# A change to a kernel

A Trainium2 kernel in raw Bass. Each change is traced through the code before it is run; then its result is given, and at the end why.

## The inputs

From the reference program:

~~~python
D_MODEL = 1024
BATCH = 1
SEQ = 1024
DEPTH = 1
DEC_BATCH = 1
DEC_SEQ = 32
PAST_LEN = 256
CHUNK = 64
Q_BLOCK = 128
N_HEADS = 8
QK_NOPE = 64
QK_ROPE = 32
V_HEAD = 64
KV_LORA = 256
Q_LORA = 768
D_ATTN = N_HEADS * V_HEAD
D_CONV = 512
CONV_W = 3
D_MIX = D_ATTN + D_CONV
D_IN_PROJ = Q_LORA + KV_LORA + QK_ROPE + 3 * D_CONV
D_FF = ((8 * D_MODEL + 3 * 256 - 1) // (3 * 256)) * 256
ROPE_THETA = 10000.0
EPS = 1e-6
SM_SCALE = (QK_NOPE + QK_ROPE) ** -0.5
kernel_name = "hybrid_mla_shortconv_streaming_step"
_drawn_inputs = setup_inputs
def setup_inputs(seed: int = 0) -> dict:
    key = jax.random.key(seed)
    ks = jax.random.split(key, 24)
    def nrm(k, shape, s):
        return jax.random.normal(k, shape, jnp.float32) * s
    return {
        "x_prompt": nrm(ks[0], (BATCH, SEQ, D_MODEL), 1.0),
        "x_sample": nrm(ks[1], (DEC_BATCH, DEC_SEQ, D_MODEL), 1.0),
        "c_prompt": nrm(ks[2], (BATCH, D_MODEL), 1.0),
        "c_sample": nrm(ks[3], (DEC_BATCH, D_MODEL), 1.0),
        "cache_kv_latent": nrm(ks[4], (DEPTH, DEC_BATCH, PAST_LEN, KV_LORA), 1.0),
        "cache_k_rope": nrm(ks[5], (DEPTH, DEC_BATCH, PAST_LEN, QK_ROPE), 1.0),
        "state_conv": nrm(ks[6], (DEPTH, DEC_BATCH, CONV_W - 1, D_CONV), 0.5),
        "w_ada": nrm(ks[7], (DEPTH, D_MODEL, 6 * D_MODEL), 0.5 * D_MODEL ** -0.5),
        "b_ada": nrm(ks[8], (DEPTH, 6 * D_MODEL), 0.02),
        "norm_mix_g": 1.0 + nrm(ks[9], (DEPTH, D_MODEL), 0.02),
        "w_in": nrm(ks[10], (DEPTH, D_MODEL, D_IN_PROJ), D_MODEL ** -0.5),
        "q_norm_g": 1.0 + nrm(ks[11], (DEPTH, Q_LORA), 0.02),
        "w_uq": nrm(ks[12], (DEPTH, Q_LORA, N_HEADS * (QK_NOPE + QK_ROPE)), Q_LORA ** -0.5),
        "kv_norm_g": 1.0 + nrm(ks[13], (DEPTH, KV_LORA), 0.02),
        "w_ukv": nrm(ks[14], (DEPTH, KV_LORA, N_HEADS * (QK_NOPE + V_HEAD)), KV_LORA ** -0.5),
        "conv_w": nrm(ks[15], (DEPTH, CONV_W, D_CONV), CONV_W ** -0.5),
        "conv_b": nrm(ks[16], (DEPTH, D_CONV), 0.02),
        "w_out": nrm(ks[17], (DEPTH, D_MIX, D_MODEL), D_MIX ** -0.5),
        "norm_ffn_g": 1.0 + nrm(ks[18], (DEPTH, D_MODEL), 0.02),
        "w_gate": nrm(ks[19], (DEPTH, D_MODEL, D_FF), D_MODEL ** -0.5),
        "w_up": nrm(ks[20], (DEPTH, D_MODEL, D_FF), D_MODEL ** -0.5),
        "w_down": nrm(ks[21], (DEPTH, D_FF, D_MODEL), D_FF ** -0.5),
        "final_norm_g": 1.0 + nrm(ks[22], (D_MODEL,), 0.02),
    }
def setup_inputs(seed=0):
    import zlib
    import numpy as np
    out = dict(_drawn_inputs(seed))
    spreads = {}
    factors = {'cache_kv_latent': 3.052,
     'cache_k_rope': 6.111,
     'state_conv': 3.357,
     'q_norm_g': 8.0,
     'w_uq': 2.837,
     'conv_b': 8.0,
     'norm_ffn_g': 8.0,
     'final_norm_g': 2.815}
    for name, (base, spread) in spreads.items():
        noise = np.random.default_rng([zlib.crc32(name.encode()), seed]).standard_normal(out[name].shape)
        drawn = base * np.exp(spread * noise) if base else spread * noise
        out[name] = __import__('jax').numpy.asarray(drawn.astype(out[name].dtype))
    for name, factor in factors.items():
        out[name] = (out[name] * factor).astype(out[name].dtype)
    return out
~~~

## The kernel

This version passes the check below. Parts that the changes do not touch are left out, as marked.

~~~python
from contextlib import ExitStack
import numpy as np
import concourse.bass as bass
from concourse import mybir
F32 = mybir.dt.float32
F32R = mybir.dt.float32r
ALU = mybir.AluOpType
ACT = mybir.ActivationFunctionType
AX_X = mybir.AxisListType.X
P = 128
D = 1024
KD = D // P
S = 1024
SD = 32
T = S + SD
# ... lines 16 to 19 left out
HEADS = 8
NOPE, ROPE, VH = 64, 32, 64
HALF = ROPE // 2
# ... lines 23 to 25 left out
NJ = DCONV // P
# ... lines 27 to 32 left out
SCALE = float(NOPE + ROPE) ** -0.5
# ... lines 34 to 40 left out
V_BADA, V_NMIX, V_QG, V_KVG, V_CW, V_CB, V_FFN, V_FIN, V_C, V_ST, V_END = (
    0, 48, 56, 62, 64, 76, 80, 88, 96, 112, 120)
SH1, SC1, G1, SH2, SC2, G2 = (8 * n for n in range(6))
# ... lines 44 to 49 left out
G_CONV = 1
# ... lines 51 to 57 left out
G_XB = G_NQ + 1
HT = T // 2
HQ = HT // 2
KH = KD // 2
# ... lines 62 to 65 left out
RING = 3
ENTRIES, PRODUCTS, KEPT_ACT, KEPT_DVE = 18, 22, 7, 15
# ... lines 68 to 79 left out
MAX_BANK = (6, 6, 6, 6, 6, 7, 7, 6, 7)
MAX_SLOTS = {(0, 0): (0,), (0, 1): (1,), (1, 0): (2,), (1, 1): (3,), (2, 0): (4, 5, 6), (2, 1): (7, 8)}
TURN_SLOT = (3, 0)
ROWS = (5, 6, 7, 8, 4, 3, 2, 1, 0)
LATE_SPLIT = 256
LATE_FINISH = (2, 4, 6, 8, 10, 12)
# ... lines 86 to 97 stand in the diff
    return [c == w and k in range(a, b) for w, a, b in ADA_LOADS].index(True)
def key_tile(v):
    return (v * P, P) if v < 10 else (S + PAST, SD)
def value_bank(v):
    return (v + NCH) % 6
def build(nc, x_prompt, x_sample, c_prompt, c_sample, cache_kv_latent, cache_k_rope, state_conv,
# ... lines 104 to 107 left out
    with ctx:
        U = T * 4
        start = nc.sbuf_base
        ctx.enter_context(nc.sbuf_tensor("arena", [P, ARENA // 4], F32))
        def at(name, shape, dt, off):
            size = 4 * int(np.prod(shape[1:]))
            assert off % 32 == 0 and off + size <= ARENA, (name, off, size)
            return nc.alloc_sbuf_tensor_at(name, shape, dt, offset=ARENA0 + off)
        ARENA0 = -(-start // 32) * 32
        X = at("X", [P, KD, T], F32, 0)
        RAW = at("RAW", [P, 2, KD * P], F32, 8 * U)
        WH = at("WH", [P, 2, KD * P], F32R, 8 * U + 8192)
        WL = at("WL", [P, 2, KD * P], F32R, 8 * U + 16384)
        o = 8 * U + 24576
        COS = at("COS", [P, T], F32, o)
        SIN = at("SIN", [P, T], F32, o + U)
        IDENT = at("IDENT", [P, P], F32, o + 2 * U)
        ONES = at("ONES", [P, P], F32, o + 2 * U + 512)
        VEC = at("VEC", [P, P], F32, o + 2 * U + 1024)
        CS = at("CS", [P, KD, 32], F32, 8 * U + 24576 + 4096)
        MOD = at("MOD", [P, 48, 2], F32, o + 2 * U + 1600)
        A1 = at("A1", [P, 2, KD], F32, o + 2 * U + 1984)
# ... lines 130 to 135 left out
        MS = at("MS", [P, UNITS + 7], F32, o + 2 * U + 2304)
        RT = at("RT", [P, UNITS + 7], F32, o + 2 * U + 2368)
        ZERO = RT[:, UNITS + 6:UNITS + 7]
        EPSC = RT[:, UNITS + 5:UNITS + 6]
        B = o + 2 * U + 2432
        HH = at("HH", [P, KD, T], F32R, B)
# ... lines 142 to 153 stand in the diff
        GG = at("GG", [P, T + 4], F32, B + 26 * U + 4256)
        ADA = at("ADA", [P, 2, KD, 2 * P], F32, B + 28 * U + 4256)
        ACC = at("ACC", [P, 2, 2, 2 * P], F32, 8 * U + 24576)
        SEL = at("SEL", [P, 4, P], F32, B + 28 * U + 20640)
        MSUM = at("MSUM", [P, 16, 16], F32, ARENA - 1024)
        SEL2 = at("SEL2", [P, 2], F32, 8 * U + 24576 + 8192)
        FULL = [at(f"FULL{n}", [P, T], F32, B + 24 * U + (0, 4256)[n]) for n in range(2)]
# ... lines 161 to 181 left out
        WQRH = [at("WQRH0", [P, KQ, HEADS * HALF], F32R, 6 * U), at("WQRH1", [P, KQ, HEADS * HALF], F32R, B + 44032)]
        WQRL = [at("WQRL0", [P, KQ, HEADS * HALF], F32R, 6 * U + 3072),
                at("WQRL1", [P, KQ, HEADS * HALF], F32R, B + 44032 + 3072)]
        WQNH = at("WQNH", [P, NJ, KQ, 2 * NOPE], F32R, B + 44032 + 6144)
        WQNL = [at(f"WQNL{j}", [P, KQ, 2 * NOPE], F32R, (B + 27136, 6 * U)[j // 2] + 3072 * (j % 2)) for j in range(NJ)]
# ... lines 187 to 195 left out
        SUMS = [at("SUMS0", [P, T], F32, B + 12416), at("SUMS1", [P, T], F32, B + 24 * U)]
        PSM = at("PSM", [P, 2, 3 * SD], F32, B + 16640)
        o = B + 24 * U + 5248
        QF = at("QF", [P, T], F32, o)
# ... lines 200 to 230 left out
        EH = at("EH", [P, RING, KH * P], F32R, 8 * U + 12288)
        EL = at("EL", [P, RING, KH * P], F32R, 8 * U + 18432)
# ... lines 233 to 239 left out
        PS = ctx.enter_context(nc.psum_tensor("PS", [P, 8, 512], F32))
# ... lines 241 to 257 left out
        ada_row_full = sem("ada_row_full")
        ada_row_kept = sem("ada_row_kept")
        ada_turned = sem("ada_turned")
# ... lines 261 to 264 left out
        mod_kept = sem("mod_kept")
        scales_ready = sem("scales_ready")
        w_hi = sem("w_hi")
        w_lo = sem("w_lo")
# ... lines 269 to 273 left out
        h_scaled = sem("h_scaled")
        h_full_dve = sem("h_full_dve")
        h_full_act = sem("h_full_act")
        h_hi = sem("h_hi")
        h_lo = sem("h_lo")
# ... lines 279 to 366 left out
        ada0_loaded = [sem(f"ada0_loaded{n}") for n in range(len(ADA_LOADS))]
# ... lines 368 to 375 left out
        wada = w_ada[0].rearrange("(k p) m -> p k m", p=P)
# ... lines 377 to 445 left out
        def _(sp):
            sp.dma_start(IDENT[:], c_ident).then_inc(ident_loaded, 16)
            for n, (a, b) in enumerate(X_LOADS):
                c = min(b, KD)
                sp.dma_start(XR[:, a:c], x_prompt[0, a * P:c * P, :].rearrange("(u p) d -> p u d", p=P))\
                    .then_inc(x_loaded[n], 16)
# ... lines 452 to 461 stand in the diff
            sp.wait_ge(vec_full, 1)
            def load_ada(n, col):
                sp.dma_start(ADA[:, n % 2], wada[:, :, bass.ds(col, 2 * P)]).then_inc(ada_loaded[n % 2], 16)
            def load_slot(s, src, k=KD, dyn=0):
                sp.wait_ge(w_lo, 2 * dyn + (s + 1))
                sp.dma_start(raw(s, k), src).then_inc(raw_loaded[s % 2], 16)
# ... lines 468 to 480 left out
            sp.wait_ge(w_lo, S_KR + 1)
            for q, done in ((0, kr_half_loaded), (1, raw_loaded[S_KR % 2])):
                sp.dma_start(raw(S_KR)[:, :, 32 * q:32 * q + HALF],
                             win[:, :, C_KR + q * HALF:C_KR + (q + 1) * HALF]).then_inc(done, 16)
# ... lines 485 to 487 left out
            for n in range(KQ):
                load_slot(S_CQ + n, win[:, :, n * P:(n + 1) * P])
                if n == 0:
# ... lines 491 to 494 left out
                    sp.wait_ge(ada_turned, 6)
# ... lines 496 to 567 left out
            def load_half(s, src, k, freed, i=0):
                if freed:
                    sp.wait_ge(entry_lo, ENTRIES * i + freed)
                sp.dma_start(weight_half(s).rearrange("p (k m) -> p k m", k=k), src).then_inc(half_loaded[s % RING], 16)
# ... lines 572 to 590 left out
            for p, n in enumerate(ROWS):
                sp.wait_ge(rows_kept, UNITS + p + 1)
                dst = y_prompt[0, n * P:(n + 1) * P, :] if n < KD else y_sample[0]
                sp.dma_start(dst, ORW[0:P if n < KD else SD, p % 4]).then_inc(y_stored[p % 4], 16)
# ... lines 595 to 600 left out
        def _(pe):
# ... lines 602 to 614 left out
            def gather_sums(bank, first, end):
# ... lines 616 to 621 left out
                mm.then_inc(ada_turned, 1)
            def begin_slot(s, dyn=0):
                pe.wait_ge(w_lo, 2 * dyn + (s + 3))
            def begin_group(g, dyn=0):
                pe.wait_ge(ps_free[g % 2], dyn + (g // 2 + 1))
# ... lines 627 to 641 left out
            def cut(pair, first=0):
                return [{k: buf[:, first + k, :] for k in range(buf.shape[1] - first)} for buf in pair]
            def weights_of(s, k=KD, m=0):
                return [{n: w[:, n, m * P:(m + 1) * P] for n in range(k)} for w in hi_lo(s, k)]
            def total(g, ss, tiles_summed):
                pe.wait_ge(summed, tiles_summed)
                begin_group(g)
# ... lines 649 to 652 left out
            def token_totals(bank, col, ss, tiles_summed):
                pe.wait_ge(summed, tiles_summed)
                for n in range(UNITS):
                    r = P if n < KD else SD
                    mm = pe.matmul(PS[0:r, bank, col + n:col + n + 1], ss[:, n * P:n * P + r], ONES[:, 0:1],
                                   start=True, stop=True)
                mm.then_inc(totals_ready, 1)
            def spread(g, norm):
                pe.wait_ge(tok_rstd, norm)
                begin_group(g)
                for n in range(UNITS):
                    r = P if n < KD else SD
                    mm = pe.matmul(PS[:, NCH * (g % 2) + n // 4, (n % 4) * P:(n % 4) * P + r],
                                   RT[0:r, n:n + 1].broadcast_to([r, P]), IDENT[0:r, 0:r], start=True, stop=True)
                mm.then_inc(ps_full[g % 2], 1)
            def ada_row(c, q):
# ... lines 669 to 675 stand in the diff
            def turn_row(n, c):
                pe.wait_ge(ada_row_kept, n + 1)
                for m in range(4):
                    mm = pe.matmul(PS[:, 6, 2 * (4 * c + m):2 * (4 * c + m) + 2], AROW[:, m * P:(m + 1) * P], SEL2[:],
# ... lines 680 to 716 stand in the diff
                begin_group(G_CONV + n, 3 * i)
                product(G_CONV + n, weights_of(n), h, range(KD))
            for n in range(2, 6):
                conv_group(n)
            with pe.Fori(1, 2) as i:
                for n in range(6):
                    conv_group(n, i)
            y = cut((YH, YL))
            begin_slot(S_COUT)
            for m in range(2):
                begin_group(G_COUT + m)
# ... lines 728 to 735 left out
            for n in range(1, 4):
                begin_slot(S_COUT + n)
                for m in range(2):
                    g = G_COUT + 2 * n + m
                    begin_group(g)
                    product(g, weights_of(S_COUT + n, NJ, m), y, range(NJ))
            for n in range(KKV):
                begin_slot(S_CKV + n)
# ... lines 744 to 831 left out
            def score_maxima(h, slot):
                for n in MAX_SLOTS.get(slot, ()):
# ... lines 834 to 840 left out
                    if t < KD:
                        for c in range(0, P * (t + 1), 512):
                            w = min(512, P * (t + 1) - c)
                            bank = MAX_BANK[n] + c // 512
# ... lines 845 to 940 left out
            def ao_step(g, k, first, last):
                t, m = divmod(g, KD)
                wh, wl = (ao_weights(m, part)[:, k * P:(k + 1) * P] for part in range(2))
# ... lines 944 to 986 left out
            def block_step(s, e, operand, k, first, last, ends):
                wh, wl = EH[:, e % RING, k * P:(k + 1) * P], EL[:, e % RING, k * P:(k + 1) * P]
# ... lines 989 to 1058 left out
            def last_down():
                i = NG - 1
                done = KEPT_DVE * i + 4
                pe.wait_ge(a_split, 2 * i + 2)
                for m in range(KD):
                    if m % 2 == 0:
                        pe.wait_ge(entry_lo, ENTRIES * i + (9 + m // 2))
                    pe.wait_ge(kept_dve, done - 4 if m == 0 else done - 3 if m == 1 else done - 1 if m == 2 else done + m - 3)
# ... lines 1067 to 1079 left out
                for j in range(2 * KD):
                    last, m = divmod(j, KD)
                    lo, hi = ((LATE_SPLIT, HT), (0, LATE_SPLIT))[last]
                    pe.wait_ge(kept_dve, done + 5 + j // 2 if j < 4 else done + 5 + j)
# ... lines 1084 to 1092 left out
                    if m % 2 == 1 and j < 2 * KD - 1:
                        if m == 1:
                            pe.wait_ge(kept_dve, done + KD * (last + 1))
                        turn(j // 2)
                pe.wait_ge(kept_dve, done + 3 * KD)
                for u in range(7, UNITS):
                    turn(u)
            def first_step(n, b, k):
                t, q = divmod(n, 4)
                wh, wl = (w[:, k * P:(k + 1) * P] for w in first_entry(2 * q + b))
# ... lines 1103 to 1142 left out
        def _(act):
            def split_hi(s, g, dyn=0, dyn_g=0):
                wait_loaded(act, s, dyn)
                wait_filled(act, g, dyn_g)
                act.activation(WH[:, s % 2, :], RAW[:, s % 2, :], ACT.Copy).then_inc(w_hi, 1)
            act.dma_start(VR[V_BADA:V_NMIX, :], b_ada[0].rearrange("(j p) -> j p", p=P)).then_inc(vec_loaded, 16)
            for row, src in ((V_NMIX, norm_mix_g[0]), (V_QG, q_norm_g[0]), (V_KVG, kv_norm_g[0]),
                             (V_CB, conv_b[0]), (V_FFN, norm_ffn_g[0]), (V_FIN, final_norm_g),
                             (V_C, c_prompt[0]), (V_C + KD, c_sample[0])):
                n = src.shape[0] // P
                act.dma_start(VR[row:row + n, :], src.rearrange("(j p) -> j p", p=P)).then_inc(vec_loaded, 16)
# ... lines 1154 to 1156 left out
            for n in range(UNITS):
# ... lines 1158 to 1165 left out
                if n == 5:
                    act.wait_ge(vec_ready, 1)
                    act.activation(CS[:, :, 0:2].rearrange("p k s -> p s k"),
                                   VEC[:, V_C:V_C + 2 * KD].rearrange("p (s k) -> p s k", s=2), ACT.Silu)\
                        .then_inc(cond_ready, 1)
            act.wait_ge(tok_var, 1)
            act.activation(MS[:, 0:UNITS], MS[:, 0:UNITS], ACT.Sqrt).then_inc(tok_dev, 1)
            def keep_row(n, c):
                act.wait_ge(ada_row_full, n + 1)
# ... lines 1175 to 1199 stand in the diff
            def root(ss, g):
                wait_kept(act, g)
                act.activation(ss[:], ss[:], ACT.Sqrt).then_inc(dev_ready, 1)
            def keep(g, dst, dyn=0):
                wait_filled(act, g, dyn)
                act.activation(in_chunks(dst), chunks(g), ACT.Copy).then_inc(ps_free[g % 2], 1)
            def begin_sums(n, dyn=0):
                act.wait_ge(ada_loaded[n % 2], 8 * dyn + 16 * (n // 2 + 1))
                act.wait_ge(acc_summed, dyn + (n + 1))
                for st in range(2):
                    act.activation(ACC[:, n % 2, st, :], ADA[:, n % 2, 0, :], ACT.Identity, bias=ZERO,
                                   scale=CS[:, 0, st:st + 1]).then_inc(acc_begun, 1)
            begin_sums(0)
            with act.Fori(0, 2) as i:
                for n in range(6):
                    j, q = divmod(n, 3)
                    begin_sums(n + 1, 6 * i)
                    split_hi(n + 2, G_CONV + n, 3 * i, 3 * i)
                    act.wait_ge((y_full, y_lo, y_full)[q], 2 * i + (j + 1))
                    keep(G_CONV + n, (UU[:, 0:T], CC[:], BB[:])[q], 3 * i)
# ... lines 1220 to 1222 left out
            for n in range(KKV):
                if n == 1:
# ... lines 1225 to 1227 left out
                    act.activation(hi_lo(S_KR)[0][:, :, 0:KRW], raw(S_KR)[:, :, 0:KRW], ACT.Copy)\
                        .then_inc(w_hi, 1)
# ... lines 1230 to 1244 left out
            def keep_rows(u):
                r, dst, kdst = (slice(0, P), lat_p, kr_p) if u < KD else (slice(0, SD), lat_s, kr_s)
# ... lines 1247 to 1255 left out
                act.dma_start(dst[0, 0, t, :], LO[r, u % 2]).then_inc(rows_stored[u % 2], 16)
# ... lines 1257 to 1299 left out
            def exponentials(h, i):
# ... lines 1301 to 1309 left out
                if i < KD:
                    nq = S - P * i
                    act.activation(PP[:, n % 2, 0:nq], PS[:, b:b + 2, :].rearrange("p b q -> p (b q)")[:, 0:nq], ACT.Exp,
                                   scale=SCALE).then_inc(exp_done, 1)
# ... lines 1314 to 1317 left out
            def keep_output(h, part):
# ... lines 1319 to 1321 left out
                src = PS[:, (4, 5, 4)[part], 0:t.stop - t.start]
# ... lines 1323 to 1326 left out
                act.activation(SUMS[j % 2][rows, t], src[VH * (1 - e):VH * (2 - e), :], ACT.Copy).then_inc(o_kept, 1)
# ... lines 1328 to 1345 left out
            def square(t, m):
                act.wait_ge(ao_kept, KD * t + m + 1)
                if m == 0:
                    dst = SS3[t][:]
                else:
                    dst = SQ3[:, m % 2, :]
                    if m >= 3 or t == 1:
                        act.wait_ge(summed, 7 + 7 * t + max(0, m - 2))
                act.activation(dst, X[:, m, t * HT:(t + 1) * HT], ACT.Square).then_inc(squared, 1)
# ... lines 1355 to 1372 left out
            def round_block(e, src, i=0):
                if e >= RING:
                    act.wait_ge(product_full, PRODUCTS * i + used_after(e - RING))
                dst = EH[:, e % RING, :]
                act.activation(dst if len(src.shape) == 2 else dst.rearrange("p (k c) -> p k c", k=2), src, ACT.Copy)\
# ... lines 1378 to 1393 left out
                    round_weights(n, ORDER[n], e, s, c, i)
            def modulate(src, m, t):
                act.wait_ge(n2_scaled, KD * t + m + 1)
                for st, c in ((0, slice(0, HT)),) if t == 0 else ((0, slice(0, S - HT)), (1, slice(S - HT, HT))):
                    ins = act.activation(src[:, c], src[:, c], ACT.Identity,
                                         bias=MOD[:, SH2 + m, st:st + 1], scale=A2[:, st, m:m + 1])
# ... lines 1400 to 1406 stand in the diff
                    token_root_half(2)
                for q in ((), (0,), (1, 2), (3, 4), (5, 6), (7,), (), ())[m]:
                    src = (N11, N21)[q // KH][:, q % KH, :]
                    modulate(src, q, 0)
                    act.wait_ge(n2_full, q + 1)
                    round_operand(("B11", "B21")[q // KH], q % KH, src)
# ... lines 1413 to 1465 left out
            def keep_product(dst, s, full, i=0):
                act.wait_ge(product_full, PRODUCTS * i + full)
                act.activation(dst, slot(s), ACT.Copy).then_inc(kept_act, 1)
# ... lines 1469 to 1530 left out
        def _(dve):
            dve.sem_inc(w_lo, 2)
# ... lines 1533 to 1543 left out
            for n in range(UNITS):
# ... lines 1545 to 1549 left out
                if n == 2:
                    dve.wait_ge(vec_full, 1)
                    dve.tensor_copy(VEC[:, 0:V_END], PS[:, 7, 0:V_END]).then_inc(vec_ready, 1)
            def add_square(ss, sq, sums, done=0):
                dve.wait_ge(squared, sums)
                dve.wait_ge(summed, done)
                dve.tensor_tensor(ss[:], ss[:], sq, ALU.add).then_inc(summed, 1)
            dve.wait_ge(square_summed, UNITS)
            dve.tensor_scalar(MS[:, 0:UNITS], MS[:, 0:UNITS], 1.0 / D, EPS, ALU.mult, ALU.add).then_inc(tok_var, 1)
            dve.wait_ge(tok_dev, 1)
            dve.reciprocal(RT[:, 0:UNITS], MS[:, 0:UNITS]).then_inc(tok_rstd, 1)
            def token_rstd(norm):
                dve.wait_ge(totals_ready, norm - 1)
                dve.tensor_scalar(MS[:, 0:KD], PS[:, 7, 0:KD], 1.0 / D, EPS, ALU.mult, ALU.add)
                dve.tensor_scalar(MS[0:SD, KD:UNITS], PS[0:SD, 7, KD:UNITS], 1.0 / D, EPS, ALU.mult, ALU.add)\
                    .then_inc(tok_var, 1)
                dve.wait_ge(tok_dev, norm)
                dve.reciprocal(RT[:, 0:UNITS], MS[:, 0:UNITS]).then_inc(tok_rstd, 1)
            def variance(ss, g, width):
                wait_filled(dve, g)
                dve.tensor_scalar(in_chunks(ss[:]), chunks(g), 1.0 / width, EPS, ALU.mult, ALU.add)\
                    .then_inc(ps_free[g % 2], 1)
            def invert(ss, n):
# ... lines 1573 to 1584 stand in the diff
                    ins = dve.tensor_tensor(MOD[:, first:first + n, st].rearrange("p (c m) -> p c m", m=2), src[:, :, st, :],
                                            VEC[:, first:first + n].rearrange("p (c m) -> p c m", m=2), ALU.add)
                ins.then_inc(mod_kept, 1)
                dve.wait_ge(mod_kept, done)
            def scales(a, sc, gain):
                for st in range(2):
                    dve.scalar_tensor_tensor(a[:, st, :], MOD[:, sc:sc + KD, st], 1.0, VEC[:, gain:gain + KD],
                                             ALU.add, ALU.mult).then_inc(scales_ready, 1)
            dve.wait_ge(vec_ready, 1)
            def scale_tokens(k):
                dve.tensor_tensor(XN[:, k, :], X[:, k, :], PS[:, 0:NCH, :].rearrange("p n c -> p (n c)")[:, 0:T],
                                  ALU.mult).then_inc(h_scaled, 1)
            def split_lo(s, dyn=0):
                dve.wait_ge(w_hi, 2 * dyn + (s + 1))
                dve.tensor_tensor(WL[:, s % 2, :], RAW[:, s % 2, :], WH[:, s % 2, :].bitcast(F32), ALU.subtract)\
                    .then_inc(w_lo, 1)
            dve.wait_ge(cond_ready, 1)
            dve.wait_ge(ident_loaded, 16)
            dve.tensor_reduce(SEL2[:], IDENT[:].rearrange("p (j s) -> p s j", j=4)[:, 0:2, :], AX_X, ALU.add)\
# ... lines 1604 to 1620 stand in the diff
                        ins = dve.tensor_scalar(FULL[k % 2][:, t], XN[:, k, t], A1[:, st, k:k + 1],
                                                MOD[:, SH1 + k, st:st + 1], ALU.mult, ALU.add)
                    ins.then_inc(h_full_dve, 1)
                    dve.wait_ge(h_full_dve, len(set(range(k + 1)) - set(FULL_BY_ACT)))
                else:
                    dve.wait_ge(h_full_act, FULL_BY_ACT.index(k) + 1)
# ... lines 1627 to 1632 stand in the diff
                    for st in range(2):
                        if k == 1:
                            dve.wait_ge(acc_begun, 2 * dyn + (2 * n + st + 1))
                        else:
                            dve.wait_ge(acc_step, 12 * dyn + (12 * n + 2 * k - 3 + st))
                        dve.scalar_tensor_tensor(acc[:, st, :], ada[:, k, :], CS[:, k, st:st + 1], acc[:, st, :],
                                                 ALU.mult, ALU.add).then_inc(acc_step if k < KD - 1 else acc_ready, 1)
                if ks[-1] == KD - 1:
# ... lines 1641 to 1643 left out
                    dve.tensor_reduce(sums, acc.rearrange("p s (b i) -> p (s b) i", i=32), AX_X, ALU.add,
                                      apply_transpose=True).then_inc(acc_summed, 1)
            dve.memset(GG[:, 0:CW - 1], 0.0)
            def conv_half(i, first):
                for n in range(6):
                    if n == 0 and first:
                        accumulate(n, 0, range(0, KH))
                        split_lo(n + 2)
# ... lines 1652 to 1654 left out
                    if n % 3 < 2:
                        split_lo(n + 2, 3 * i)
# ... lines 1657 to 1663 left out
                    dve.tensor_copy(GG[:, S + 2:S + 4],
                                    VEC[:, V_ST:V_END].rearrange("p (r j) -> p r j", r=CW - 1)[:, :, bass.ds(j, 1)]
                                    .rearrange("p r a -> p (r a)"))
                    dve.tensor_tensor(GG[:, 2:S + 2], CC[:, 0:S], UU[:, 0:S], ALU.mult)
                    dve.tensor_tensor(GG[:, S + 4:], CC[:, S:T], UU[:, S:T], ALU.mult).then_inc(gated, 1)
# ... lines 1669 to 1671 left out
                    taps = [VEC[:, bass.ds(V_CW + NJ * w + j, 1)] for w in range(CW)]
                    dve.tensor_scalar(UU[:], GG[:, 0:T + 2], taps[0], VEC[:, bass.ds(V_CB + j, 1)],
                                      ALU.mult, ALU.add).then_inc(conv_step, 1)
                    for w in (1, 2):
                        dve.wait_ge(conv_step, 3 * j + w)
                        dve.scalar_tensor_tensor(UU[:], GG[:, w:T + 2 + w], taps[w], UU[:], ALU.mult, ALU.add)\
                            .then_inc(conv_step, 1)
                    split_lo(n + 2, 3 * i)
                    wait_kept(dve, g, 3 * i)
                    dve.wait_ge(conv_step, 3 * j + 3)
                    dve.tensor_tensor(CC[:, 0:S], BB[:, 0:S], UU[:, 0:S], ALU.mult)
                    dve.tensor_tensor(CC[:, S:T], BB[:, S:T], UU[:, S + 2:T + 2], ALU.mult).then_inc(y_full, 1)
                    dve.wait_ge(y_full, j + 2)
                    dve.tensor_copy(tile_of(YH, j), CC[:]).then_inc(y_hi, 1)
                    dve.wait_ge(y_hi, j + 1)
                    dve.tensor_tensor(tile_of(YL, j), CC[:], tile_of(YH, j).bitcast(F32), ALU.subtract)\
                        .then_inc(y_lo, 1)
            conv_half(0, True)
            with dve.Fori(1, 2) as i:
# ... lines 1691 to 1697 stand in the diff
                for src, t, st in streams(g):
                    dst = X[:, m, t] if isinstance(m, int) else X[:, bass.ds(m, 1), t].rearrange("p a t -> p (a t)")
                    if t.start == 0:
                        dst = dst.rearrange("p (n c) -> p n c", n=2)
                    scalar = MOD[:, gate + m, st:st + 1] if isinstance(m, int) else \
                        MOD[:, bass.ds(m + gate, 1), st:st + 1].rearrange("p a s -> p (a s)")
                    ins = dve.scalar_tensor_tensor(dst, src, scalar, dst, ALU.mult, ALU.add)
                ins.then_inc(ps_free[g % 2], 1)
            for n in range(4):
# ... lines 1707 to 1711 left out
                if n < 3:
                    split_lo(S_COUT + n + 2)
            dve.memset(KR[0:64, :], 0.0).then_inc(zeroed, 1)
            dve.memset(SSQ[:], 0.0).then_inc(zeroed, 1)
            split_lo(S_CKV + 1)
            dve.wait_ge(w_hi, S_KR + 1)
            kr = hi_lo(S_KR)[0]
            dve.tensor_tensor(kr[:, :, KRW:P], raw(S_KR)[:, :, 0:KRW], kr[:, :, 0:KRW].bitcast(F32), ALU.subtract)\
                .then_inc(w_lo, 1)
            split_lo(S_KR + 1)
# ... lines 1722 to 1728 stand in the diff
            dve.wait_ge(k_rope_part, 1)
            dve.tensor_tensor(in_chunks(CQ[0:KRW, KQ - 1, :]), in_chunks(CQ[0:KRW, KQ - 1, :]),
                              chunks(g, slice(0, KRW)), ALU.add).then_inc(ps_free[g % 2], 1)
            wait_kept(dve, g)
            lo, up = slice(0, HALF), slice(32, 32 + HALF)
            parts = ((slice(0, S), 0), (slice(S, T), PAST))
            for dst, wide, rows, src_rows, table in (
                    (KR, 1, lo, lo, COS), (TR, 0, lo, up, SIN), (KR, 1, up, lo, SIN), (TR, 0, up, up, COS)):
                for t, off in parts:
                    ins = dve.tensor_tensor(dst[rows, t.start + off * wide:t.stop + off * wide],
                                            CQ[src_rows, KQ - 1, t], table[src_rows, t], ALU.mult)
            ins.then_inc(k_rope_part, 1)
            dve.wait_ge(k_rope_part, 2)
            for rows, op in ((lo, ALU.subtract), (up, ALU.add)):
# ... lines 1743 to 1747 left out
            def rest_rotary(q):
                c = NOPE + q * HALF
                hi, lo = (w[q][:].rearrange("p k (h c) -> p k h c", h=HEADS) for w in (WQRH, WQRL))
                dve.wait_ge(wq_rotary, q + 1)
                dve.tensor_tensor(lo, wq[:, :, :, c:c + HALF], hi.bitcast(F32), ALU.subtract).then_inc(wq_rotary_lo, 1)
            def rest_query(j):
                hi, lo = (w.rearrange("p k (e c) -> p k e c", e=2) for w in (WQNH[:, j], WQNL[j][:]))
                dve.wait_ge(wqn_ready, j + 1)
                dve.tensor_tensor(lo, wq[:, :, 2 * j:2 * j + 2, 0:NOPE], hi.bitcast(F32), ALU.subtract).then_inc(wqn_lo, 1)
            for n in range(KQ):
# ... lines 1758 to 1761 left out
                if n == 1:
                    for f in range(KKV):
                        for t in (slice(0, S), slice(S, T)):
                            dve.scalar_tensor_tensor(CKV[:, f, t], CKV[:, f, t], VEC[:, V_KVG + f:V_KVG + f + 1],
                                                     SSK[:, t], ALU.mult, ALU.mult).then_inc(lat_ready, 1)
# ... lines 1767 to 1773 left out
                dve.tensor_tensor(CQL[:, n, :], CQ[:, n, :], CQH[:, n, :].bitcast(F32), ALU.subtract).then_inc(cq_lo, 1)
                dve.wait_ge(summed, n + 1)
                dve.tensor_tensor(SSQ[:], SSQ[:], SQ2[:], ALU.add).then_inc(summed, 1)
# ... lines 1777 to 1788 left out
            for buf in (QROT[:, 0, :], QROT[:, 1, :], SIN[:], COS[:]):
                dve.tensor_tensor(buf, buf, SSQ[:], ALU.mult).then_inc(q_rope_step, 1)
            wait_filled(dve, G_XB)
            dve.wait_ge(q_rope_step, 4)
            ins = dve.tensor_tensor(in_chunks(QF[:]), chunks(G_XB), in_chunks(SIN[:]), ALU.mult)
            ins.then_inc(q_part, 1)
            dve.wait_ge(q_part, 1)
            dve.tensor_tensor(QROT[:, 0, :], QROT[:, 0, :], QF[:], ALU.subtract).then_inc(q_rope_step, 1)
# ... lines 1797 to 1800 left out
            dve.tensor_tensor(QROT[:, 1, :], QROT[:, 1, :], QF[:], ALU.add).then_inc(q_rope_step, 1)
# ... lines 1802 to 1807 left out
            def rest_latents(count, t):
                dve.wait_ge(kv_hi, count)
                dve.tensor_tensor(LATL[:, :, t], LAT[:, :, t], LATH[:, :, t].bitcast(F32), ALU.subtract).then_inc(kv_lo, 1)
            for j in range(NJ):
# ... lines 1812 to 1815 left out
                if j == 0:
# ... lines 1817 to 1820 left out
                    dve.tensor_tensor(WKNL[:].rearrange("p k j (e c) -> p (k j e) c", e=2), wkv[:, :, 0:NOPE],
                                      hi.bitcast(F32), ALU.subtract).then_inc(kv_lo, 1)
                    hi = WVH[:].rearrange("p k (h c) -> p (k h) c", h=HEADS)
                    dve.wait_ge(kv_hi, 2)
                    dve.tensor_tensor(wkv_lo[:, :, NOPE:], wkv[:, :, NOPE:], hi.bitcast(F32), ALU.subtract).then_inc(kv_lo, 1)
# ... lines 1826 to 1837 left out
            def maxima(h, n):
# ... lines 1839 to 1843 left out
                first = 512 * (MAX_BANK[n] - 6) + (384 if t == 0 else 0)
                src = PS[0:nq, 6:8, :].rearrange("p b k -> p (b k)")[:, first:first + nk]
                dve.reduce_max(MX[0:nq, h % 2, t:t + 1], src, AX_X).then_inc(max_ready, 1)
# ... lines 1847 to 1862 left out
            def invert_sums(j):
                dve.wait_ge(o_kept, 6 * j + 6)
                for n in range(4):
                    c = slice(n * (T // 4), (n + 1) * (T // 4))
                    ins = dve.reciprocal(SUMS[j % 2][:, c], SUMS[j % 2][:, c])
# ... lines 1868 to 1900 left out
            def rest_ao(m):
                dve.wait_ge(aw_hi, m + 1)
                hi, lo = (ao_weights(m, part).rearrange("p (k c) -> p k c", k=NJ) for part in range(2))
                dve.tensor_tensor(lo, ao_block(m), hi.bitcast(F32), ALU.subtract).then_inc(aw_lo, 1)
            def invert_last_sums(t):
                dve.wait_ge(o_kept, 3 * HEADS - 1 + t)
                for n in range(2):
                    c = slice(t * HT + n * HQ, t * HT + (n + 1) * HQ)
                    ins = dve.reciprocal(SUMS[1][:, c], SUMS[1][:, c])
# ... lines 1910 to 1919 left out
            def add_half(t, m):
# ... lines 1921 to 1925 left out
                if t == 0:
                    dst = X[:, m, 0:HT].rearrange("p (n c) -> p n c", n=2)
                    ins = dve.scalar_tensor_tensor(dst, slot(s), MOD[:, G1 + m, 0:1], dst, ALU.mult, ALU.add)
                else:
                    for src, c, st in ((PS[:, 2 * s, 0:HQ], slice(HT, HT + HQ), 0),
                                       (PS[:, 2 * s + 1, 0:S - HT - HQ], slice(HT + HQ, S), 0),
                                       (PS[:, 2 * s + 1, S - HT - HQ:HQ], slice(S, T), 1)):
                        ins = dve.scalar_tensor_tensor(X[:, m, c], src, MOD[:, G1 + m, st:st + 1], X[:, m, c],
# ... lines 1934 to 1994 left out
            def scale_half(m, t):
                if m == 0:
                    dve.wait_ge(rstd_spread, t + 1)
                if t == 0:
                    dst = (N11, N21)[m // KH][:, m % KH, :]
                else:
                    dst = (N12, N22)[m // KH][:, m % KH, :]
                dve.tensor_tensor(dst, X[:, m, t * HT:(t + 1) * HT], rstd_row(), ALU.mult).then_inc(n2_scaled, 1)
            def rest_first(q):
                src = (N11, N21)[q // KH][:, q % KH, :]
# ... lines 2005 to 2059 left out
            def times_up(m, t, kept_d, gated, i=0):
                dve.wait_ge(silu_done, 3 * i + gated)
                dve.wait_ge(kept_dve, KEPT_DVE * i + kept_d)
                dve.tensor_tensor(part(SG, m, t), part(SG, m, t), part(UP, m, t), ALU.mult).then_inc(up_done, 1)
            def rest_gated_rows(m, done):
                dve.wait_ge(a_rounded, done + m + 1)
                dve.tensor_tensor(AL[:, m, :], SG[:, m, :], AH[:, m, :].bitcast(F32), ALU.subtract).then_inc(a_split, 1)
            def add_down(m, full, i=0):
                dve.wait_ge(product_full, PRODUCTS * i + full)
                b = 4 * (1 - m % 2)
                for src, t, st in ((PS[:, b:b + 3, 0:HQ], slice(0, 3 * HQ), 0),
                                   (PS[:, b + 3, 0:S - 3 * HQ], slice(3 * HQ, S), 0),
                                   (PS[:, b + 3, S - 3 * HQ:HQ], slice(S, T), 1)):
                    dst = X[:, m, t]
                    if t.start == 0:
                        dst = dst.rearrange("p (n c) -> p n c", n=3)
                    ins = dve.scalar_tensor_tensor(dst, src, MOD[:, G2 + m, st:st + 1], dst, ALU.mult, ALU.add)
                ins.then_inc(kept_dve, 1)
# ... lines 2078 to 2126 left out
            def up(last, i):
# ... lines 2128 to 2145 left out
                dve.tensor_tensor(part(SG, 1, 0), part(SG, 1, 0), slot(2), ALU.mult).then_inc(kept_dve, 1)
# ... lines 2147 to 2162 left out
            dve.tensor_tensor(E3L[:].rearrange("p (k c) -> p k c", k=2), down_block(3, 4),
                              E3H[:].rearrange("p (k c) -> p k c", k=2).bitcast(F32), ALU.subtract).then_inc(entry_lo, 1)
            def add_last(m):
                dve.wait_ge(product_full, PRODUCTS * (NG - 1) + 9 + m)
                s = (1, 0, 3, 2)[m % 4]
                for src, c, st in ((PS[:, 2 * s, 0:HQ], slice(HT, HT + HQ), 0),
                                   (PS[:, 2 * s + 1, 0:S - HT - HQ], slice(HT + HQ, S), 0),
                                   (PS[:, 2 * s + 1, S - HT - HQ:HQ], slice(S, T), 1)):
                    ins = dve.scalar_tensor_tensor(X[:, m, c], src, MOD[:, G2 + m, st:st + 1], X[:, m, c],
                                                   ALU.mult, ALU.add)
                ins.then_inc(kept_dve, 1)
            def add_late(j):
                last, m = divmod(j, KD)
                lo, hi = ((LATE_SPLIT, HT), (0, LATE_SPLIT))[last]
                dve.wait_ge(product_full, PRODUCTS * (NG - 1) + 9 + KD + j)
                dve.scalar_tensor_tensor(X[:, m, lo:hi], PS[:, LATE_BANKS[j % 4], 0:hi - lo], MOD[:, G2 + m, 0:1],
                                         X[:, m, lo:hi], ALU.mult, ALU.add).then_inc(kept_dve, 1)
            def finish_rows(u):
# ... lines 2181 to 2186 left out
                dve.scalar_tensor_tensor(ORW[0:r, u % 4, :], turned(u), RT[0:r, u:u + 1], GF[0:r], ALU.mult, ALU.mult)\
# ... lines 2188 to 2190 left out
            dve.wait_ge(tables_loaded, 48)
            for j in range(2 * KD):
                add_late(j)
                if j in LATE_FINISH:
                    finish_rows(LATE_FINISH.index(j))
            for u in range(len(LATE_FINISH), UNITS):
# ... lines 2197 to 2202 stand in the diff
            for a in range(4):
                rows = slice(32 * a, 32 * a + 32)
                for c in range(4):
                    ins = pool.tensor_copy(SEL[rows, c, 32 * c:32 * c + 32], IDENT[rows, rows])
            ins.then_inc(key_ends_set, 1)
            pool.wait_ge(wq_scaled, KQ)
# ... lines 2209 to 2288 left out
~~~

## The check

Each version is built for the chip and then run in the instruction-level simulator with its race detector on. The run must end, and the outputs must be finite and agree with the reference within bounds. A version can fail by a data race, a semaphore race, a deadlock, NaN or inf, wrong values, a read of memory that it has not written, or a refusal by the build. The simulator fills memory that was never written with NaN and refuses most reads of bytes that still belong to an earlier tile. The race detector takes semaphore waits and drains, with what follows from them, as order. Queue order serves between TensorE's matmuls and transposes, except in the row-tile case below; on another engine it does not order a compute instruction's write after an earlier compute instruction's read, whatever the distance. It also counts as data races, when nothing orders them, two engines on one PSUM bank and 32-partition quadrant, reads included; two matmuls from different row tiles of one tiling mode into one bank and quadrant; and two Pool instructions in which different Q7 cores both read or both write the same 16 partitions, the cores being counted from each operand's start partition. A wait on an engine's compute instruction covers its earlier compute instructions. Most reads of SBUF or PSUM bytes last written under another tensor's name are refused, padding included.

## Change 1, to the kernel above

~~~diff
--- before.py
+++ after.py
@@ -86,12 +86,12 @@
 LATE_BANKS = (2, 3, 0, 1)
 Q_GROUP = (0, 1, 0, 0)
 K_GROUP = (1, 1, 0, 1)
-FULL_BY_ACT = (3, 6)
+FULL_BY_ACT = (1, 3, 6)
 SQUARES = KKV + KQ + 2 * KD
 X_LOADS = ((0, 1), (1, 3), (3, 5), (5, 7), (7, 9))
-ADA_LOADS = ((0, 0, 4), (0, 4, 8), (1, 0, 4), (1, 4, 8), (2, 0, 8), (3, 0, 4), (3, 4, 8))
+ADA_LOADS = ((0, 0, 4), (0, 4, 8), (2, 0, 4), (2, 4, 8), (1, 0, 8), (3, 0, 4), (3, 4, 8))
 LATE = 3
-ADA_BANK = (4, 5, 7, 3)
+ADA_BANK = (4, 7, 5, 7)
 def x_load(u):
     return [u in range(*r) for r in X_LOADS].index(True)
 def ada_load(c, k):
@@ -142,12 +142,12 @@
         HL = at("HL", [P, KD, T], F32R, B + 8 * U)
         YH = at("YH", [P, NJ, T], F32R, B + 16 * U)
         YL = at("YL", [P, NJ, T], F32R, B + 20 * U)
-        ADA0 = at("ADA0", [P, KD, 16 * P], F32, B)
+        ADA0 = [at(f"ADA0_{c}", [P, KD, 4 * P], F32, B + (0, 4 * U, 8 * U, 12 * U)[c]) for c in range(4)]
         XN = at("XN", [P, KD, T], F32, B + 16 * U)
         XJ = at("XJ", [P, D], F32, B + 16 * U)
         XR = at("XR", [P, UNITS, D], F32, B + 24 * U)
         VR = at("VR", [P, P], F32, B + 24 * U + 36864)
-        AROW = at("AROW", [P, 4 * P], F32, B + 65536)
+        AROW = at("AROW", [P, 4 * P], F32, 8 * U + 24576 + 5632)
         UU = at("UU", [P, T + 2], F32, B + 24 * U)
         CC = at("CC", [P, T], F32, B + 24 * U + 4256)
         BB = at("BB", [P, T], F32, B + 25 * U + 4256)
@@ -452,10 +452,10 @@
                 if b > KD:
                     sp.dma_start(XR[0:SD, KD], x_sample[0]).then_inc(x_loaded[n], 16)
             for n, (c, a, b) in enumerate(ADA_LOADS):
-                if (c, a) == (3, 0):
+                if (c, a) == (1, 0):
                     for s, col in ((0, C_U), (1, C_GC)):
                         sp.dma_start(raw(s), win[:, :, col:col + P]).then_inc(raw_loaded[s], 16)
-                sp.dma_start(ADA0[:, a:b, c * 4 * P:(c + 1) * 4 * P], wada[:, a:b, c * 4 * P:(c + 1) * 4 * P])\
+                sp.dma_start(ADA0[c][:, a:b], wada[:, a:b, c * 4 * P:(c + 1) * 4 * P])\
                     .then_inc(ada0_loaded[n], 16)
             sp.wait_ge(x_turned, UNITS)
             sp.wait_ge(square_summed, UNITS)
@@ -669,7 +669,7 @@
                 pe.wait_ge(ada0_loaded[ada_load(c, q * KH)], 16)
                 for k in range(q * KH, (q + 1) * KH):
                     j = k % 4
-                    mm = pe.matmul(PS[32 * j:32 * (j + 1), ADA_BANK[c], :], CS[:, k, :], ADA0[:, k, c * 4 * P:(c + 1) * 4 * P],
+                    mm = pe.matmul(PS[32 * j:32 * (j + 1), ADA_BANK[c], :], CS[:, k, :], ADA0[c][:, k, :],
                                    start=(k < 4), stop=(k >= 4))
                 if q == 1:
                     mm.then_inc(ada_row_full, 1)
@@ -680,37 +680,63 @@
                                    start=True, stop=True)
                 mm.then_inc(ada_turned, 1)
             pe.wait_ge(cond_ready, 1)
+            ada_row(0, 0)
             pe.wait_ge(x_kept_dve, UNITS)
             spread(G_N1, 1)
-            ada_row(0, 0)
             ada_row(0, 1)
             pe.wait_ge(sel_ready, 1)
-            for c in range(1, 4):
-                ada_row(c, 0)
-                turn_row(c - 1, c - 1)
-                ada_row(c, 1)
-            turn_row(3, 3)
+            ada_row(2, 0)
+            turn_row(0, 0)
+            ada_row(2, 1)
+            turn_row(1, 2)
             h = cut((HH, HL))
-            begin_slot(0)
-            begin_slot(1)
             begin_group(G_CONV)
-            begin_group(G_CONV + 1)
-            def front_step(n, k):
+            def front_part(n, k, lo):
                 b = NCH * ((G_CONV + n) % 2)
                 wh, wl = weights_of(n)
-                pe.wait_ge(h_hi, k + 1)
-                for q, (w, x) in enumerate(((wh, HH), (wl, HH), (wh, HL))):
-                    if q == 2:
-                        pe.wait_ge(h_lo, k + 1)
+                if lo:
+                    pe.wait_ge(h_lo, k + 1)
+                else:
+                    pe.wait_ge(h_hi, k + 1)
+                for q, (w, x) in (((2, (wh, HL)),) if lo else ((0, (wh, HH)), (1, (wl, HH)))):
+                    if q == 0 and k == 0:
+                        pe.wait_ge(w_hi, n + 1)
+                    if q == 1 and k == 0:
+                        pe.wait_ge(w_lo, n + 3)
                     for c in range(NCH):
                         mm = pe.matmul(PS[:, b + c, 0:CH], w[k], x[:, k, c * CH:(c + 1) * CH],
                                        start=(k == 0 and q == 0), stop=(k == KD - 1 and q == 2))
-                if k == KD - 1:
+                if k == KD - 1 and lo:
                     mm.then_inc(ps_full[(G_CONV + n) % 2], 1)
-            for k in range(KD + LATE):
+            def front_step(n, k):
+                front_part(n, k, False)
+                front_part(n, k, True)
+            for k in range(KH):
+                front_part(0, k, False)
+            ada_row(1, 0)
+            ada_row(1, 1)
+            front_part(0, 0, True)
+            begin_group(G_CONV + 1)
+            front_part(1, 0, False)
+            front_part(0, 1, True)
+            front_part(1, 1, False)
+            turn_row(2, 1)
+            front_part(1, 2, False)
+            front_part(0, 2, True)
+            front_part(1, 3, False)
+            pe.wait_ge(ada_row_kept, 3)
+            ada_row(3, 0)
+            front_part(0, 3, True)
+            front_part(1, 0, True)
+            ada_row(3, 1)
+            front_part(1, 1, True)
+            front_part(1, 2, True)
+            turn_row(3, 3)
+            front_part(1, 3, True)
+            for k in range(KH, KD + LATE):
                 if k < KD:
                     front_step(0, k)
-                if k >= LATE:
+                if k >= KH + LATE:
                     front_step(1, k - LATE)
             def conv_group(n, i=0):
                 begin_slot(n, 3 * i)
@@ -1175,25 +1201,37 @@
                 if n >= 1:
                     act.wait_ge(ada_turned, n)
                 act.activation(AROW[:], PS[:, ADA_BANK[c], :], ACT.Copy).then_inc(ada_row_kept, 1)
-            for c in range(3):
-                keep_row(c, c)
-            for n in range(2):
+            def round_slot(n):
                 wait_loaded(act, n)
                 act.activation(WH[:, n, :], RAW[:, n, :], ACT.Copy).then_inc(w_hi, 1)
+            def scale_tile(dst, k):
+                for st, t in ((0, slice(0, S)), (1, slice(S, T))):
+                    ins = act.activation(dst[:, t], XN[:, k, t], ACT.Identity,
+                                         bias=MOD[:, SH1 + k, st:st + 1], scale=A1[:, st, k:k + 1])
+                return ins
+            def scale_hi(k):
+                act.wait_ge(h_scaled, k + 1)
+                scale_tile(HH[:, k, :], k).then_inc(h_hi, 1)
+            def scale_full(k):
+                if k >= 2:
+                    act.wait_ge(h_lo, k - 1)
+                scale_tile(FULL[k % 2], k).then_inc(h_full_act, 1)
+            keep_row(0, 0)
+            keep_row(1, 2)
+            round_slot(0)
+            act.wait_ge(scales_ready, 2)
+            for k in range(KH):
+                scale_hi(k)
+            round_slot(1)
+            scale_full(1)
+            keep_row(2, 1)
+            scale_full(3)
             keep_row(3, 3)
-            act.wait_ge(scales_ready, 2)
-            for k in range(KD):
-                act.wait_ge(h_scaled, k + 1)
-                for st, t in ((0, slice(0, S)), (1, slice(S, T))):
-                    ins = act.activation(HH[:, k, t], XN[:, k, t], ACT.Identity,
-                                         bias=MOD[:, SH1 + k, st:st + 1], scale=A1[:, st, k:k + 1])
-                ins.then_inc(h_hi, 1)
+            act.wait_ge(scales_ready, 4)
+            for k in range(KH, KD):
+                scale_hi(k)
                 if k in FULL_BY_ACT:
-                    act.wait_ge(h_lo, k - 1)
-                    for st, t in ((0, slice(0, S)), (1, slice(S, T))):
-                        ins = act.activation(FULL[k % 2][:, t], XN[:, k, t], ACT.Identity,
-                                             bias=MOD[:, SH1 + k, st:st + 1], scale=A1[:, st, k:k + 1])
-                    ins.then_inc(h_full_act, 1)
+                    scale_full(k)
             def token_root(norm):
                 act.wait_ge(tok_var, norm)
                 act.activation(MS[:, 0:UNITS], MS[:, 0:UNITS], ACT.Sqrt).then_inc(tok_dev, 1)
@@ -1400,7 +1438,7 @@
                 ins.then_inc(n2_full, 1)
             def round_operand(name, k, src):
                 act.activation(HBH[name][:, k, :], src, ACT.Copy).then_inc(operand_hi, 1)
-            act.wait_ge(scales_ready, 4)
+            act.wait_ge(scales_ready, 6)
             for m in range(KD):
                 square(1, m)
                 if m == 0:
@@ -1573,12 +1611,21 @@
                 dve.wait_ge(dev_ready, n + 1)
                 dve.reciprocal(ss[:], ss[:]).then_inc(rstd_ready, 1)
                 dve.wait_ge(rstd_ready, n + 1)
-            def add_bias(bank, first, n, done):
-                src = PS[:, bank, 0:2 * n].rearrange("p (m s) -> p m s", s=2)
+            def add_row_bias(c):
+                src = PS[:, 6, 8 * c:8 * c + 8].rearrange("p (m s) -> p m s", s=2)
                 for st in range(2):
-                    ins = dve.tensor_tensor(MOD[:, first:first + n, st], src[:, :, st], VEC[:, first:first + n], ALU.add)
+                    ins = dve.tensor_tensor(MOD[:, 4 * c:4 * c + 4, st], src[:, :, st], VEC[:, 4 * c:4 * c + 4], ALU.add)
                 ins.then_inc(mod_kept, 1)
-                dve.wait_ge(mod_kept, done)
+            def first_scales(q):
+                add_row_bias(q)
+                add_row_bias(q + 2)
+                dve.wait_ge(mod_kept, 2 * q + 2)
+                ks = slice(KH * q, KH * (q + 1))
+                for st in range(2):
+                    dve.scalar_tensor_tensor(A1[:, st, ks], MOD[:, SC1 + KH * q:SC1 + KH * (q + 1), st], 1.0,
+                                             VEC[:, V_NMIX + KH * q:V_NMIX + KH * (q + 1)], ALU.add, ALU.mult)\
+                        .then_inc(scales_ready, 1)
+                dve.wait_ge(scales_ready, 2 * q + 2)
             def add_late_bias(bank, first, n, done):
                 src = PS[:, bank, 0:2 * n].rearrange("p (c s m) -> p c s m", s=2, m=2)
                 for st in range(2):
@@ -1604,17 +1651,18 @@
                 .then_inc(sel_ready, 1)
             wait_filled(dve, G_N1)
             dve.wait_ge(x_kept_dve, UNITS)
-            for k in range(KD):
+            for k in range(KH + 1):
+                scale_tokens(k)
+            dve.wait_ge(ada_turned, 2)
+            first_scales(0)
+            for k in range(KH + 1, KD):
                 scale_tokens(k)
             dve.wait_ge(h_scaled, KD)
             dve.sem_inc(ps_free[G_N1 % 2], 1)
-            split_lo(0)
-            split_lo(1)
-            dve.wait_ge(ada_turned, 4)
-            add_bias(6, 0, 16, 1)
-            scales(A1, SC1, V_NMIX)
-            dve.wait_ge(scales_ready, 2)
             for k in range(KD):
+                if k == KH:
+                    dve.wait_ge(ada_turned, 4)
+                    first_scales(1)
                 if k not in FULL_BY_ACT:
                     dve.wait_ge(h_lo, max(k - 1, 0))
                     for st, t in ((0, slice(0, S)), (1, slice(S, T))):
@@ -1627,6 +1675,7 @@
                 dve.wait_ge(h_hi, k + 1)
                 dve.tensor_tensor(HL[:, k, :], FULL[k % 2][:], HH[:, k, :].bitcast(F32), ALU.subtract).then_inc(h_lo, 1)
             dve.wait_ge(h_lo, KD)
+            dve.wait_ge(w_lo, 4)
             def accumulate(n, dyn=0, ks=range(KD)):
                 acc, ada = ACC[:, n % 2], ADA[:, n % 2]
                 for k in ks[1:] if ks[0] == 0 else ks:
@@ -1691,7 +1740,7 @@
                 conv_half(i, False)
             accumulate(0, 12, range(0, KH))
             dve.wait_ge(ada_turned, 5)
-            add_late_bias(7, 16, 24, 2)
+            add_late_bias(7, 16, 24, 5)
             scales(A2, SC2, V_FFN)
             def add_gated(g, gate, m, dyn_g=0):
                 wait_filled(dve, g, dyn_g)
@@ -1722,7 +1771,7 @@
             dve.wait_ge(squared, 2)
             dve.tensor_tensor(SSK[:], SSK[:], SQ2[:], ALU.add).then_inc(summed, 1)
             dve.wait_ge(ada_turned, 6)
-            add_late_bias(6, 40, 8, 3)
+            add_late_bias(6, 40, 8, 6)
             g = G_KR
             dve.wait_ge(tables_loaded, 32)
             dve.wait_ge(zeroed, 2)
@@ -2197,6 +2246,9 @@
                 finish_rows(u)
         @block.gpsimd
         def _(pool):
+            for n in range(2):
+                pool.wait_ge(w_hi, n + 1)
+                pool.tensor_tensor(WL[:, n, :], RAW[:, n, :], WH[:, n, :].bitcast(F32), ALU.subtract).then_inc(w_lo, 1)
             pool.memset(SEL[:], 0.0).then_inc(key_ends_set, 1)
             pool.wait_ge(ident_loaded, 16)
             pool.wait_ge(key_ends_set, 1)
~~~

### Trace

1. Hunks, in order.
 - Constants: `FULL_BY_ACT` gains 1. `ADA_LOADS` and `ADA_BANK` give column blocks 0, 2, 1, 3 the banks 4, 5, 7, 7.
 - `ADA0` becomes four tensors at B + 0, 4U, 8U, 12U. `AROW` moves to 8U+24576+5632.
 - SP: loads go to `ADA0[c]`; RAW slots load before (1,0).
 - PE: `ada_row(0, 0)` precedes `x_kept_dve`. `front_part` splits hi and lo steps, interleaved with rows 1 and 3.
 - ACT: `keep_row`, `round_slot`, `scale_hi` and `scale_full` are reordered. The later `scales_ready` wait becomes 6.
 - DVE: `first_scales(q)` works in halves. `split_lo(0)` and `split_lo(1)` go, and late `mod_kept` counts are 5 and 6.
 - Pool: two subtractions into WL, incrementing `w_lo`.

2. Space. U is 1056·4 = 4224. Each `ADA0_c` takes 8·512·4 = 16384 bytes, below 4U = 16896. The last ends at 50688+16384 = 67072, below XN at 16U = 67584. AROW relative to 8U+24576 is 5632 to 7680. ACC ends at 4096, CS spans 4096 to 5120, and SEL2 starts at 8192, so the printed neighbours are clear. It lies inside SIN (4224 to 8448). SIN needs the CS bytes too, and CS serves the late accumulation; a `sp.wait_ge(ada_turned, 6)` stands among the later loads, while the exact table load is left out.

3. Loads. `ada_load(1, 0)` and `ada_load(1, 4)` both find index 4, (1,0,8). `ada_load(2, 4)` finds index 3. Only one tuple has (c, a) == (1, 0), so the RAW loads are issued once.

4. Does HH or HL overwrite live ADA0? HH[0..3] covers ADA0_0: ACT waited `ada_row_full` 1 in `keep_row(0, 0)`. HL[0..3] covers ADA0_2: DVE waited `ada_turned` 2, after row 2. HH[4..7] covers ADA0_1: ACT waited `ada_row_full` 3. HL[4..7] covers ADA0_3: DVE waits `ada_turned` 4 at k == KH. Each overwrite has its wait.

5. Row turns. PE calls `turn_row(0,0)`, `(1,2)`, `(2,1)`, `(3,3)`; ACT keeps the same pairs. `keep_row(n)` waits `ada_turned` n, so AROW is not overwritten while PE reads it. Bank 6 columns are 8c to 8c+8, and `add_row_bias(c)` reads the same. For q=0 rows 0 and 2 give MOD 0..3 and 8..11, exactly SH1 and SC1 for k=0..3. For q=1 they are 4..7 and 12..15.

6. Could DVE read bank 6 while PE runs `turn_row(2, 1)`? That turn waits `ada_row_kept` 3. ACT reaches `keep_row(2, 1)` only after `act.wait_ge(scales_ready, 2)`, which follows DVE's two biases behind `dve.wait_ge(mod_kept, 2 * q + 2)`. The read is over. `first_scales(1)` waits `ada_turned` 4, after the last turn.

7. Banks 4, 5 and 7. Group G_CONV uses banks 3, 4, 5. Its first matmul waits `h_hi` 1, which ACT gives after keeping rows 0 and 2, so banks 4 and 5 have been read. Row 1 in bank 7 is kept before `pe.wait_ge(ada_row_kept, 3)`, then `ada_row(3, 0)` overwrites it. The earlier VEC content of bank 7 was copied before `vec_ready`, and `cond_ready` follows that on ACT.

8. `ada_row(0, 0)` now runs before `x_kept_dve` reaches UNITS, with only `cond_ready` and its load ahead. It writes bank 4. Do the X transposes leave bank 4 with a pending reader? The Trainium skill's PSUM page makes any two engines on one bank and quadrant a collision. Which banks the transposes use stands in left-out lines (602 to 621, 1545 to 1549). If bank 4 holds one of the last units, the change races; the printed code does not say. Its CS operand is safe as printed: ACT writes columns 0:2 before `cond_ready`; the filling of the other columns is left out, though DVE's early work is covered through `vec_ready`.

9. Group 2 occupies banks 0 to 2, which DVE's `scale_tokens` reads. `begin_group(G_CONV + 1)` waits `ps_free[0]` ≥ 2. DVE gives it by `sem_inc` after `h_scaled` KD, and nothing before that waits on PE beyond `ada_turned` 2, already issued. No cycle there.

10. The circular waits by hand. PE: front_part(0, 0..3, hi) needs `h_hi` 1..4, available after `scales_ready` 2. Rows 1 need only their load. `h_lo` 1 is from DVE k=0. `front_part(1, 0, False)` needs `w_hi` 2 and `w_lo` 4: ACT rounds slot 1 after `scale_hi(3)`, then Pool subtracts. `h_lo` 2 needs ACT's `scale_full(1)`, which has no wait. `turn_row(2)` needs `keep_row(2)`, which needs row 1 and `ada_turned` 2. `scale_full(3)` waits `h_lo` 2. `h_lo` 4 follows before `keep_row(3)`. `keep_row(3)` needs `ada_row_full` 4 and `ada_turned` 3, both earlier on PE. Only then do DVE and ACT need `ada_turned` 4 and `scales_ready` 4. The chain advances.

11. FULL buffers. DVE owns k=0,2,4,5,7, counts 1 to 5, matching the set difference. ACT's indices are 1:1, 3:2, 6:3. FULL[1]: k=1, then ACT k=3 waits `h_lo` 2, k=5 waits `h_lo` 4, k=7 waits 6. FULL[0]: k=2 waits 1, k=4 waits 3, k=6 waits 5. Each waits for the previous reader. XN reads follow `h_scaled`.

12. Accumulation coverage. Group 1 gets hi 0..3 and lo 0..3, then k=4..7. Group 2 likewise, with k−LATE = 4..7 for k=7..10. Start is at k=0, q=0; stop and `ps_full` fall on k=7 lo, the last matmuls of each group. Nothing is doubled or lost.

13. `w_lo` now has two incrementing engines. DVE's opening 2 precede Pool's, through the transposes kept by DVE and the rows that lead to `w_hi`. Level 3 is 2 plus Pool's first, level 4 the second. DVE waits `w_lo` 4 before `split_lo(2)`, so no later increment can stand in. SP's load of slot 2 waits for 3, after Pool's read of RAW 0. ACT's overwrite of WH slot 0 waits on that load and on the filled group, so Pool and PE have read it.

14. Pool operands are SBUF, on the same 128 partitions, so each Q7 core keeps its own. SEL's memset is delayed until after `w_hi` 2; no printed Pool increment feeds `w_hi`. `SEL2`, not SEL, gates the turns.

15. Counts: `mod_kept` is 4, then 5 and 6; `scales_ready` is 4, then 6 after A2, as ACT waits. MOD and A1 halves are disjoint bytes while ACT reads the first.

16. Weighing: no printed ordering fails. The riskiest new access is `ada_row(0, 0)` in bank 4 ahead of `x_kept_dve`, which no printed line closes. Among traced accesses the riskiest is the second use of bank 6, closed by `act.wait_ge(scales_ready, 2)`. The forecast is a pass, with a PSUM race on bank 4 as the chief alternative.

Verdict before the run: it passes the check (chance of passing: 69 in 100).

### Result

The version passed the check. It also gave the right result on a Trainium2 chip.

## Why change 1 passed

A near version failed with a data race:

~~~text
RaceCondition: Single-core race (core 0)
WRITE(AROW_81) without proper synchronization with prior op WRITE(ADA0_3_76) that updates ada0_loaded6 to 16, but this WRITE only waited on ada0_loaded6 >= 0. The prior op is SDMA packets on HWDGE queue of SP (qSPDynamicHW) engines 0,1,2,3,4,5,6,7,8,9,10,11,12,13,14,15 (#15 on engine 0).
Prior Instruction I-221 :  SP DMACopy out=[dt.float32@ADA0_3_76_set+2048:[[4096, 128], [512, 4], [1, 512]]] in=[dt.float32@in_w_ada_set+3147264:[[6144, 128], [786432, 4], [1, 512]]] queue=qSPDynamicHW mode=Copy oob_is_err=True cce_op=AluOpType.bypass single_packet=False ant_dge_precooked=True  update:S[ada0_loaded6]+=16
[cut]
~~~

From that version to this one:

~~~diff
--- before.py
+++ after.py
@@ -148,5 +148,5 @@
         XR = at("XR", [P, UNITS, D], F32, B + 24 * U)
         VR = at("VR", [P, P], F32, B + 24 * U + 36864)
-        AROW = at("AROW", [P, 4 * P], F32, B + 65536)
+        AROW = at("AROW", [P, 4 * P], F32, 8 * U + 24576 + 5632)
         UU = at("UU", [P, T + 2], F32, B + 24 * U)
         CC = at("CC", [P, T], F32, B + 24 * U + 4256)
~~~

The place that could most easily have broken is where `AROW` sits. The single `ADA0` took 8·2048·4 = 65536 bytes, so in the passing kernel it ended exactly where `AROW` began, at B + 65536. Its four replacements start at multiples of 4U = 16896, so `ADA0_3` covers B + 50688 to B + 67072, 1536 bytes past that point.

The near version kept `AROW` at B + 65536. Its message names `WRITE(AROW_81)` against `WRITE(ADA0_3_76)`, the load that raises `ada0_loaded6`, entry (3, 4, 8). The shared bytes are row k = 7 of `ADA0_3`, columns 128 to 511. `keep_row` waits `ada_row_full` n + 1 and `ada_turned` n; for rows 0, 2 and 1 neither covers load 6, which only PE awaits, in `ada_row(3, 1)`. The message does not say which `keep_row` it was; the first is likely.

This version has `AROW = at("AROW", [P, 4 * P], F32, 8 * U + 24576 + 5632)`. Relative to 8U + 24576 that is 5632 to 7680, between the end of `CS` (5120) and `SEL2` (8192), far below B. The deciding rule, from the check and the message: an engine's write over bytes that an earlier DMA writes must be ordered after that DMA, as by a wait on the DMA's semaphore or by what follows from such a wait. The address sums come from the code.

The trace in hindsight. The forecast was right. Step 2 decided it: it put the end of `ADA0_3` at 67072 and the new `AROW` at 5632 to 7680, clear of `ACC`, `CS` and `SEL2`. It did not compare the old address, B + 65536, with that end, which is why the move was needed. 

Step 8 rested on left-out lines: it asked whether bank 4 still had a reader when `ada_row(0, 0)` runs ahead of `x_kept_dve`. The pass shows the checker found no race there. Step 2 left the table load open as well, and the run reported nothing against it. Step 16 named bank 4 and bank 6 as the riskiest accesses, not `AROW`.

To carry over. When one buffer is split into pieces at padded offsets, recompute each piece's end and compare it with every tensor that began exactly where the old buffer stopped, here `AROW` at B + 65536.
